# A change to a kernel

A Trainium2 kernel in raw Bass. Each change is traced through the code before it is run; then its result is given, and at the end why.

## The inputs

From the reference program:

~~~python
D_MODEL = 2048
BATCH = 1
SEQ = 256
DEPTH = 1
CHUNK = 64
Q_BLOCK = 128
MEM_LEN = 256
EPS = 1e-6
CONV_WIDTH = 1024
SHORT_CONV_K = 3
DIFF_HEADS = 8
DIFF_QK_DIM = 64
DIFF_V_DIM = 2 * DIFF_QK_DIM
DIFF_QK_WIDTH = DIFF_HEADS * 2 * DIFF_QK_DIM
DIFF_WIDTH = DIFF_HEADS * DIFF_V_DIM
CROSS_HEADS = 4
CROSS_HEAD_DIM = 256
CROSS_WIDTH = CROSS_HEADS * CROSS_HEAD_DIM
N_BRANCH = 3
D_FF = 5632
FFN_CONV_K = 3
IN_SPLITS = (CONV_WIDTH, CONV_WIDTH, CONV_WIDTH, DIFF_QK_WIDTH, DIFF_QK_WIDTH, DIFF_WIDTH, CROSS_WIDTH)
IN_WIDTH = sum(IN_SPLITS)
IN_OFFSETS = tuple(int(o) for o in np.cumsum(IN_SPLITS)[:-1])
kernel_name = "hybrid_gated_conv_diffattn_memxattn_block"
_drawn_inputs = setup_inputs
def setup_inputs(seed: int = 0) -> dict:
    key = jax.random.key(seed)
    ks = jax.random.split(key, 26)
    def nrm(k, shape, scale):
        return jax.random.normal(k, shape, jnp.float32) * scale
    def gain(k, shape):
        return 1.0 + 0.05 * jax.random.normal(k, shape, jnp.float32)
    L, D = DEPTH, D_MODEL
    return {
        "x": nrm(ks[0], (BATCH, SEQ, D), 1.0),
        "mem": nrm(ks[1], (BATCH, MEM_LEN, D), 1.0),
        "g_mix_pre": gain(ks[2], (L, D)),
        "w_in": nrm(ks[3], (L, D, IN_WIDTH), D ** -0.5),
        "w_gate": nrm(ks[4], (L, D, N_BRANCH * D), D ** -0.5),
        "b_gate": nrm(ks[5], (L, N_BRANCH * D), 0.02),
        "conv_w": nrm(ks[6], (L, SHORT_CONV_K, CONV_WIDTH), SHORT_CONV_K ** -0.5),
        "w_conv_out": nrm(ks[7], (L, CONV_WIDTH, D), CONV_WIDTH ** -0.5),
        "lambda_q1": nrm(ks[8], (L, DIFF_QK_DIM), 0.1),
        "lambda_k1": nrm(ks[9], (L, DIFF_QK_DIM), 0.1),
        "lambda_q2": nrm(ks[10], (L, DIFF_QK_DIM), 0.1),
        "lambda_k2": nrm(ks[11], (L, DIFF_QK_DIM), 0.1),
        "g_diff_sub": gain(ks[12], (L, DIFF_V_DIM)),
        "w_diff_out": nrm(ks[13], (L, DIFF_WIDTH, D), DIFF_WIDTH ** -0.5),
        "g_mem": gain(ks[14], (L, D)),
        "w_mem_kv": nrm(ks[15], (L, D, 2 * CROSS_WIDTH), D ** -0.5),
        "w_cross_out": nrm(ks[16], (L, CROSS_WIDTH, D), CROSS_WIDTH ** -0.5),
        "w_o": nrm(ks[17], (L, D, D), D ** -0.5),
        "g_mix_post": gain(ks[18], (L, D)),
        "g_ffn_pre": gain(ks[19], (L, D)),
        "w_up": nrm(ks[20], (L, D, 2 * D_FF), D ** -0.5),
        "ffn_conv_w": nrm(ks[21], (L, FFN_CONV_K, 2 * D_FF), FFN_CONV_K ** -0.5),
        "w_down": nrm(ks[22], (L, D_FF, D), D_FF ** -0.5),
        "g_ffn_post": gain(ks[23], (L, D)),
    }
def setup_inputs(seed=0):
    import zlib
    import numpy as np
    out = dict(_drawn_inputs(seed))
    spreads = {}
    factors = {'b_gate': 8.0, 'lambda_k1': 8.0, 'lambda_q2': 8.0, 'g_mem': 8.0}
    for name, (base, spread) in spreads.items():
        noise = np.random.default_rng([zlib.crc32(name.encode()), seed]).standard_normal(out[name].shape)
        drawn = base * np.exp(spread * noise) if base else spread * noise
        out[name] = __import__('jax').numpy.asarray(drawn.astype(out[name].dtype))
    for name, factor in factors.items():
        out[name] = (out[name] * factor).astype(out[name].dtype)
    return out
~~~

## The kernel

This version passes the check below. Parts that the changes do not touch are left out, as marked.

~~~python
from contextlib import ExitStack
import concourse.bass as bass
from concourse import mybir
F32 = mybir.dt.float32
F32R = mybir.dt.float32r
ALU = mybir.AluOpType
ACT = mybir.ActivationFunctionType
AX = mybir.AxisListType
P = 128
NT = 2
TOK = NT * P
CW = 512
BPC = CW // P
KB = 2
RING = 4
EPS = 1e-6
LAMBDA_INIT = 0.8 - 0.6 * 1.0
AHEAD = 1
def build_block_kernel(nc, x, mem, g_mix_pre, w_in, w_gate, b_gate, conv_w, w_conv_out,
                       lambda_q1, lambda_k1, lambda_q2, lambda_k2, g_diff_sub, w_diff_out,
                       g_mem, w_mem_kv, w_cross_out, w_o, g_mix_post,
                       g_ffn_pre, w_up, ffn_conv_w, w_down, g_ffn_post, out):
    D = x.shape[2]
    CONV = conv_w.shape[2]
    FF = w_down.shape[1]
    CROSS = w_cross_out.shape[1]
    DIFF = w_diff_out.shape[1]
    DH, DQK = 8, 64
    CH, CHD = 4, CROSS // 4
    DK = D // P
    HK = CONV // P
    FK = FF // P
    NCH = D // CW
    NUP = FF // CW
    GATE_OF = (0, 2, 1)
# ... lines 36 to 40 left out
    NP = len(proj)
    turned = [p for p in proj if p[0] in ("mk", "xq", "cv", "cb", "dq", "dk")]
    TI = {p: k for k, p in enumerate(turned)}
    X_PREP = [(1, 7), (2, 7), (3, 7), (4, 5)]
    CROSS_STEP = 7
    T_MERGE = len(turned)
    T_UP = T_MERGE + NCH
    CB = DK // KB
    OB = HK // KB
    DB = FK // KB
    DBV = -(-DB // RING) * RING
    SB = CB + OB
    N_BR = NP * CB
    N_O = N_BR + 3 * NCH * SB
    N_UP = N_O + NCH * CB
    N_DN = N_UP + 2 * NUP * CB
    E_BR = NP // 2
    E_O = E_BR + 3 * NCH
    E_UP = E_O + NCH // 2
    E_DN = E_UP + NUP
    with ExitStack() as ctx:
        def sem(name):
            return ctx.enter_context(nc.semaphore(name))
        K = 1024
        base = -(-nc.sbuf_base // 32) * 32
        CONST, CONST_SIZE = 48 * K, 3 * K + 512
        RA = CONST + CONST_SIZE
        RB = RA + 32 * K
        RD = RB + 32 * K
        RC = RD + 76 * K
        ctx.enter_context(nc.sbuf_tensor("arena", [P, (RC + 16 * K) // 4], F32))
        def at(name, offset, shape, dt=F32):
            return nc.alloc_sbuf_tensor_at(name, shape, dt, offset=base + offset)
        raw = [at(f"raw{s}", 4 * K * s, [P, KB, CW]) for s in range(RING)]
        w_hi = [at(f"w_hi{s}", 16 * K + 4 * K * s, [P, KB, CW], F32R) for s in range(RING)]
        w_lo = [at(f"w_lo{s}", 32 * K + 4 * K * s, [P, KB, CW], F32R) for s in range(RING)]
# ... lines 77 to 85 left out
        ident = const("ident", [P, P])
        NV = 2 * DK + 3 * HK + 1
        gmem_v = const("gmem_v", [P, DK])
# ... lines 89 to 95 left out
        sq_mem = const("sq_mem", [P, NT])
# ... lines 97 to 124 left out
        memT_hi = at("memT_hi", RB, [P, DK, TOK], F32R)
        memT_lo = at("memT_lo", RB + 16 * K, [P, DK, TOK], F32R)
# ... lines 127 to 132 left out
        mem_sb = at("mem_sb", RC, [P, NT, D])
# ... lines 134 to 174 left out
        down_junk = at("down_junk", RB + 104 * K, [P, CW])
        PS = ctx.enter_context(nc.psum_tensor("PS", [P, 8, CW], F32))
        ACC = [PS[:, 0:2, :], PS[:, 2:4, :]]
        TURN = PS[:, 4:6, :].rearrange("p b (c t) -> p (b c) t", t=TOK)
        SCORE = PS[:, 6:8, :]
        SCORE_T = PS[:, 6:8, :].rearrange("p b (c t) -> p (b c) t", t=TOK)
        mem_in = [sem(f"mem_in{g}") for g in range(NCH)]
        x_in = [sem(f"x_in{g}") for g in range(NCH)]
        gmem_in, vec_in, lam_in, up_rows_in = (sem(n) for n in ("gmem_in", "vec_in", "lam_in", "up_rows_in"))
        bias_in, xres_in, gpost_in, glast_in = (sem(n) for n in ("bias_in", "xres_in", "gpost_in", "glast_in"))
        raw_in = [sem(f"raw_in{s}") for s in range(RING)]
        stream_pace = sem("stream_pace")
        norm_pace = sem("norm_pace")
        hi_ready = sem("hi_ready")
        lo_ready = sem("lo_ready")
        block_done = sem("block_done")
        evacuated = [sem("evacuated0"), sem("evacuated1")]
        ident_ready, zero_ready, const_turned, const_ready = (sem(n) for n in ("ident_ready", "zero_ready", "const_turned", "const_ready"))
        prep_turned, prep_hi, prep_lo = (sem(n) for n in ("prep_turned", "prep_hi", "prep_lo"))
        squares = sem("squares")
        rms_ready = sem("rms_ready")
        rms_mean = sem("rms_mean")
        lam_mul, lam_dot, lam_e, lam_ready = (sem(n) for n in ("lam_mul", "lam_dot", "lam_e", "lam_ready"))
        turned_done = sem("turned_done")
        turned_read = sem("turned_read")
# ... lines 200 to 210 left out
        block = ctx.enter_context(nc.Block())
        def cols(w, k0, c0):
            return w[0, k0 * P:(k0 + KB) * P, bass.ds(c0, CW)].rearrange("(c p) n -> p c n", p=P)
        def down_landed(j, i):
            per_chunk = len(range(i % RING, DB, RING))
            return 4 * N_DN + 16 * (j * per_chunk + i // RING + 1)
        @block.sync
        def _(sp):
            def load(n, i, w, k0, c0):
                if not isinstance(n, int) or n + i >= RING:
                    sp.wait_ge(lo_ready, n + i - RING + 1)
                    if not isinstance(n, int):
                        sp.sem_inc(stream_pace, 1)
                sp.dma_start(raw[i % RING][:], cols(w, k0, c0)).then_inc(raw_in[i % RING], 16)
            def constants():
                for dst, src in ((vec_rows[0:DK, :], g_mix_pre[0].rearrange("(b p) -> b p", p=P)),
                                 (vec_rows[DK:2 * DK, :], g_ffn_pre[0].rearrange("(b p) -> b p", p=P)),
                                 (vec_rows[2 * DK:2 * DK + 3 * HK, :], conv_w[0].rearrange("k (b p) -> (k b) p", p=P)),
                                 (vec_rows[2 * DK + 3 * HK:NV, :], g_diff_sub)):
                    sp.dma_start(dst, src).then_inc(vec_in, 16)
                sp.dma_start(up_rows[0:2 * FK, :, :], ffn_conv_w[0].rearrange("k (b p) -> b k p", p=P)).then_inc(up_rows_in, 16)
                for n, l in enumerate((lambda_q1, lambda_k1, lambda_q2, lambda_k2)):
                    sp.dma_start(lam_rows[:, n, :], l[0].partition_broadcast(P)).then_inc(lam_in, 16)
            for c, (name, half) in enumerate(proj):
                for i in range(CB):
                    if c == 0 and i < NCH:
                        sp.dma_start(mem_sb[:, :, i * CW:(i + 1) * CW],
                                     mem[0, :, i * CW:(i + 1) * CW].rearrange("(t p) n -> p t n", p=P)).then_inc(mem_in[i], 16)
                    if name == "mk":
                        load(c * CB, i, w_mem_kv, i * KB, half * CW)
                    elif name == "mv":
                        load(c * CB, i, w_mem_kv, i * KB, CROSS + half * CW)
                    else:
                        load(c * CB, i, w_in, i * KB, in_cols[name] + half * CW)
                    if c == 0 and i == NCH - 1:
                        constants()
                    if c == 0 and i >= NCH:
                        g = i - NCH
                        sp.dma_start(x_sb[:, :, g * CW:(g + 1) * CW],
                                     x[0, :, g * CW:(g + 1) * CW].rearrange("(t p) n -> p t n", p=P)).then_inc(x_in[g], 16)
            def branch_step(r, j):
                q = NCH * r + j
                n = N_BR + SB * q
                for i in range(CB):
                    load(n, i, w_gate, i * KB, GATE_OF[r] * D + j * CW)
                    if r == 1 and isinstance(j, int) and i in (5, 7):
                        t = (5, 7).index(i)
                        sp.wait_ge(block_done, N_BR + SB * NCH)
                        sp.dma_start(x_res[:, t, :], x[0, t * P:(t + 1) * P, :]).then_inc(xres_in, 16)
                    if i == 4:
                        sp.wait_ge(evacuated[0], E_BR + q)
                        if not isinstance(q, int):
                            sp.sem_inc(stream_pace, 1)
                        sp.dma_start(bias_bc[:], b_gate[0, bass.ds(GATE_OF[r] * D + j * CW, CW)].partition_broadcast(P)).then_inc(bias_in, 16)
                for i in range(OB):
                    load(n, CB + i, (w_conv_out, w_cross_out, w_diff_out)[r], i * KB, j * CW)
            for r in range(3):
                branch_step(r, 0)
                if r == 2:
                    sp.wait_ge(block_done, N_BR + SB * 2 * NCH)
                    sp.dma_start(g_post[:], g_mix_post[0, :].partition_broadcast(P)).then_inc(gpost_in, 16)
                with sp.Fori(1, NCH) as j:
                    branch_step(r, j)
# ... lines 274 to 281 left out
            def down_chunk(j):
                for i in range(DB):
                    load(N_DN + DBV * j, i, w_down, i * KB, j * CW)
                    if i == 6 and isinstance(j, int):
                        sp.wait_ge(block_done, N_DN)
                        sp.dma_start(g_last[:], g_ffn_post[0, :].partition_broadcast(P)).then_inc(glast_in, 16)
# ... lines 288 to 304 left out
            def rms(dst, sums, width):
                nc.gpsimd.tensor_scalar(mean_sq[:], sums, 1.0 / width, EPS, ALU.mult, ALU.add).then_inc(rms_mean, 1)
                rms_count[0] += 1
                pool.wait_ge(rms_mean, rms_count[0])
                nc.gpsimd.tensor_tensor(dst, mean_sq[:], minus_half[:], ALU.pow).then_inc(rms_ready, 1)
                pool.wait_ge(rms_ready, rms_count[0])
# ... lines 311 to 337 left out
        def _(act):
# ... lines 339 to 341 left out
            nc.scalar.activation(table_warm[:], minus_half[:], ACT.Exp)
            def split(n, i, landed=None, inc=1):
                act.wait_ge(raw_in[i % RING], 4 * n + 16 * (i // RING + 1) if landed is None else landed)
                if not isinstance(n, int) or n + i >= RING:
                    act.wait_ge(block_done, n + i - RING + 1)
                nc.scalar.activation(w_hi[i % RING][:], raw[i % RING][:], ACT.Copy).then_inc(hi_ready, inc)
            def prepare(G, g, src, gains, dst):
                act.wait_ge(prep_turned, G + 1)
                for b in range(BPC):
                    last = nc.scalar.activation(dst[:, BPC * g + b, :], src[:, b, :], ACT.Copy,
                                                scale=gains[:, BPC * g + b:BPC * g + b + 1])
                    if b % KB == KB - 1:
                        last.then_inc(prep_hi, 1)
            def row_squares(n, src, dst, t):
                if n:
                    act.wait_ge(squares, n)
                nc.scalar.activation(junk_wide[:], src[:, t, :], ACT.Square, accum_out=dst[:, t:t + 1]).then_inc(squares, 1)
            def evacuate(c, n_end, dst, scale):
                act.wait_ge(block_done, n_end)
                for t in range(NT):
                    last = nc.scalar.activation(dst[:, t, :], ACC[c % 2][:, t, :], ACT.Copy, scale=scale[:, t:t + 1])
                last.then_inc(evacuated[c % 2], 1)
            def after_projection(c):
                name, half = proj[c]
                s = slice(half * CW, (half + 1) * CW)
                n_end = (c + 1) * CB
                if c == 0:
                    act.wait_ge(rms_ready, 1)
                if c == 4:
                    act.wait_ge(rms_ready, 2)
                if name == "mv":
                    evacuate(c, n_end, mv_tok[:, :, s], r_mem)
                elif name == "dv":
                    evacuate(c, n_end, v_tok[:, :, s], r_x)
                elif name == "cc":
                    if half:
                        act.wait_ge(evacuated[(c - 1) % 2], (c - 1) // 2 + 1)
                    evacuate(c, n_end, cc_sb, r_x)
                elif name != "cv":
                    if TI[proj[c]]:
                        act.wait_ge(turned_done, TI[proj[c]])
                    evacuate(c, n_end, stage, r_mem if name == "mk" else r_x)
            def first_tap(k, dst, taps):
                act.wait_ge(turned_done, k + 1)
                for b in range(BPC):
                    last = nc.scalar.activation(dst[:, b, :], TURN[:, b, :], ACT.Copy, scale=taps[b])
                last.then_inc(tap0, 1)
            def cross_exp(h):
                act.wait_ge(x_top, h + 1)
                for t in range(NT):
                    last = nc.scalar.activation(p_cross[:, t, :], PS[:, 6, t * TOK:(t + 1) * TOK], ACT.Exp,
                                                bias=neg_top[:, 0, t:t + 1], scale=CHD ** -0.5,
                                                accum_out=psum_e[:, 0, t:t + 1])
                last.then_inc(x_exp, 1)
            act.wait_ge(const_ready, 1)
            prepare(0, 0, TURN, gmem_v, memT_hi)
            for c, (name, half) in enumerate(proj):
                for i in range(CB):
                    split(c * CB, i)
                    if i == 3 and c:
                        after_projection(c - 1)
                    if c == 0 and i in (1, 3, 5):
                        g = (i + 1) // 2
                        prepare(g, g, (TURN, SCORE_T)[g % 2], gmem_v, memT_hi)
                    if c == 0 and i >= 6:
                        row_squares(i - 6, mem_sb, sq_mem, i - 6)
                    if (c, i) in X_PREP:
                        g = X_PREP.index((c, i))
                        if g == 0:
                            act.wait_ge(const_ready, 3)
                        prepare(NCH + g, g, SCORE_T, g_pre_v, hT_hi)
                    if c == 1 and i in (4, 5):
                        if i == 4:
                            for g in range(NCH):
                                act.wait_ge(x_in[g], 16)
                        row_squares(i - 2, x_sb, sq_x, i - 4)
                    if c == 1 and i == 6:
                        act.wait_ge(lam_dot, 1)
# ... lines 420 to 424 left out
                    if i == 6 and c and proj[c - 1][0] == "cb":
                        hp = proj[c - 1][1]
                        act.wait_ge(turned_read, TI[proj[c - 1]] + 1)
                        nc.scalar.activation(y_conv_hi[:, BPC * hp:BPC * (hp + 1), :], y_tmp[:], ACT.Copy).then_inc(yconv_hi, 1)
                    h = c - CROSS_STEP
                    if 0 <= h < CH:
                        if i == 4:
                            cross_exp(h)
                        if i == 7:
                            act.wait_ge(x_pT, h + 1)
                            nc.scalar.activation(p_crossT[:], PS[:, 7, :].rearrange("p (a b) -> p a b", a=NT), ACT.Copy).then_inc(x_pT_sb, 1)
                        if i == 7:
                            act.wait_ge(x_oT, h + 1)
                            nc.scalar.activation(y_cross_hi[:, 2 * h:2 * h + 2, :],
                                                 PS[:, 6, :].rearrange("p (a b) -> p a b", a=2), ACT.Copy).then_inc(x_hi, 1)
            def merge_hi(j):
                act.wait_ge(turned_done, T_MERGE + j + 1)
                nc.scalar.activation(mixT_hi[:, bass.ds(BPC * j, BPC), :], TURN, ACT.Copy, scale=0.5).then_inc(mix_hi, 1)
            def branch_step(r, j, jp):
                q = NCH * r + j
                n = N_BR + SB * q
                for i in range(SB):
                    split(n, i)
                    if i == 3 and isinstance(q, int) and q == 0:
                        after_projection(NP - 1)
                    if i == 5 and r == 2 and jp is not None:
                        merge_hi(jp)
                    if r < 2:
                        if i == 4:
                            act.wait_ge(d_top, q + 1)
                            for t, (s0, s1) in enumerate(((0, P), (P, 3 * P))):
                                for m in range(2):
                                    last = nc.scalar.activation(p_diff[:, m, s0:s1], SCORE[:, m, s0:s1], ACT.Exp,
                                                                bias=neg_top[:, t, m:m + 1], scale=DQK ** -0.5,
                                                                accum_out=psum_e[:, t, m:m + 1])
                            last.then_inc(d_exp, 1)
                        if i == 7:
                            act.wait_ge(d_aT, q + 1)
                            nc.scalar.activation(a_diffT[:], PS[:, 4, 0:3 * P], ACT.Copy).then_inc(d_aT_sb, 1)
                        if i == 8:
                            act.wait_ge(d_o, q + 1)
                            for t in range(NT):
                                last = nc.scalar.activation(o_diff[:, t, :], PS[:, 5, t * P:(t + 1) * P], ACT.Square,
                                                            accum_out=sq_o[:, t:t + 1])
                            last.then_inc(d_sq, 1)
                        if i == 11:
                            act.wait_ge(d_oT, q + 1)
                            nc.scalar.activation(y_diff_hi[:, bass.ds(q, 1), :], PS[:, 4, 0:TOK].rearrange("p (a t) -> p a t", a=1), ACT.Copy,
                                                 scale=g_sub[:, 0:1]).then_inc(d_hi, 1)
                    if i == 11:
                        act.wait_ge(evacuated[0], E_BR + q + 1)
                        act.wait_ge(evacuated[1], E_BR + q)
                        nc.scalar.activation(gate_tanh[:], gate_pre[:], ACT.Tanh, scale=0.5).then_inc(gate_ready, 1)
# ... lines 478 to 495 left out
            def up_evacuate(k, n_end, parity):
                act.wait_ge(turned_done, k)
                act.wait_ge(block_done, n_end)
                for t in range(NT):
                    last = nc.scalar.activation(up_stage[:, t, :], ACC[parity][:, t, :], ACT.Copy, scale=r_h2[:, t:t + 1])
                last.then_inc(evacuated[parity], 1)
            def up_first_tap(k, dst, blk):
                act.wait_ge(turned_done, k + 1)
                for b in range(BPC):
                    last = nc.scalar.activation(dst[:, b, :], TURN[:, b, :], ACT.Copy, scale=up_taps[:, 2, bass.ds(blk + b, 1)])
                last.then_inc(tap0, 1)
# ... lines 507 to 546 left out
            def down_squares(jp):
                act.wait_ge(block_done, N_DN + DBV * (jp + 1))
                for t in range(NT):
                    act.wait_ge(down_sq, AHEAD + NT * jp + t)
                    nc.scalar.activation(down_junk[:], PS[:, bass.ds(NT * jp + t, 1), :].rearrange("p a n -> p (a n)"), ACT.Square,
                                         accum_out=sq_part2[:, t, bass.ds(jp, 1)]).then_inc(down_sq, 1)
# ... lines 553 to 563 left out
        @block.vector
        def _(dve):
            def split(n, i, inc=1):
                dve.wait_ge(hi_ready, n + i + 1)
                nc.vector.tensor_tensor(w_lo[i % RING][:], raw[i % RING][:], w_hi[i % RING][:].bitcast(F32),
                                        ALU.subtract).then_inc(lo_ready, inc)
            def prepare(G, g, src, gains, hi, lo):
                for b in range(BPC):
                    kb = BPC * g + b
                    if b % KB == 0:
                        dve.wait_ge(prep_hi, 2 * G + b // KB + 1)
                    last = nc.vector.scalar_tensor_tensor(out=lo[:, kb, :], in0=src[:, b, :], scalar=gains[:, kb:kb + 1],
                                                          in1=hi[:, kb, :].bitcast(F32), op0=ALU.mult, op1=ALU.subtract)
                    if b % KB == KB - 1:
                        last.then_inc(prep_lo, 1)
            dve.sem_inc(prod_done, AHEAD)
            dve.sem_inc(act_lo_done, AHEAD)
            dve.wait_ge(const_turned, 1)
            nc.vector.tensor_copy(gmem_v[:], PS[:, 0, 0:DK]).then_inc(const_ready, 1)
            dve.wait_ge(const_ready, 1)
            prepare(0, 0, TURN, gmem_v, memT_hi, memT_lo)
            def constants():
                dve.wait_ge(const_turned, 2)
                nc.vector.tensor_copy(vecs[:], PS[:, 2, 0:NV]).then_inc(const_ready, 1)
                nc.vector.tensor_copy(up_taps[:], PS[:, 3, 0:6 * FK].rearrange("p (k b) -> p k b", k=3)).then_inc(const_ready, 1)
                dve.wait_ge(const_ready, 3)
                nc.vector.tensor_scalar(g_sub[:], vecs[:, NV - 1:NV], 1.0 - LAMBDA_INIT, None, ALU.mult).then_inc(const_ready, 1)
                dve.wait_ge(lam_in, 64)
                nc.vector.tensor_tensor(lam_prod[:], lam_rows[:, 0:4:2, :], lam_rows[:, 1:4:2, :], ALU.mult).then_inc(lam_mul, 1)
                dve.wait_ge(lam_mul, 1)
                nc.vector.tensor_reduce(lam_dots[:], lam_prod[:], AX.X, ALU.add).then_inc(lam_dot, 1)
# ... lines 595 to 605 left out
            def conv_count(k):
                if isinstance(k, int) and k < T_UP:
                    return [TI[("cv", 0)], TI[("cv", 1)]].index(k)
                return k - T_UP + 2
            def after_projection(c, i):
                name, half = proj[c]
                k = TI.get(proj[c])
                s = slice(half * BPC, (half + 1) * BPC)
                if i == 3 and name == "cv":
                    dve.wait_ge(turned_done, k)
                    dve.wait_ge(evacuated[(c - 1) % 2], (c - 1) // 2 + 1)
                    dve.wait_ge(block_done, (c + 1) * CB)
                    for t in range(NT):
                        last = nc.vector.scalar_tensor_tensor(out=stage[:, t, :], in0=ACC[c % 2][:, t, :], scalar=r_x[:, t:t + 1],
                                                              in1=cc_sb[:, t, :], op0=ALU.mult, op1=ALU.mult)
                    last.then_inc(evacuated[c % 2], 1)
                if i == 5 and name == "cv":
                    turned_conv(k, convT[:, s, :], lambda m, b: taps_v[:, m * HK + half * BPC + b:m * HK + half * BPC + b + 1])
                if i == 5 and name in ("mk", "xq", "dq", "dk"):
                    dve.wait_ge(turned_done, k + 1)
                    dst = {"mk": mkT, "xq": xqT, "dq": qT, "dk": kT}[name]
                    nc.vector.tensor_copy(dst[:, s, :], TURN).then_inc(turned_read, 1)
                if i == 5 and name == "cb":
                    dve.wait_ge(turned_done, k + 1)
                    if half == 0:
                        dve.wait_ge(turned_read, TI[("cv", 1)] + 1)
                    else:
                        dve.wait_ge(yconv_lo, 1)
                    nc.vector.tensor_tensor(y_tmp[:], TURN, convT[:, s, :], ALU.mult).then_inc(turned_read, 1)
                if i == 6 and name == "cb":
                    dve.wait_ge(yconv_hi, half + 1)
                    nc.vector.tensor_tensor(y_conv_lo[:, s, :], y_tmp[:], y_conv_hi[:, s, :].bitcast(F32),
                                            ALU.subtract).then_inc(yconv_lo, 1)
            for c, (name, half) in enumerate(proj):
                for i in range(CB):
                    split(c * CB, i)
                    if c:
                        after_projection(c - 1, i)
                    if c == 0 and i in (1, 3, 5):
                        g = (i + 1) // 2
                        prepare(g, g, (TURN, SCORE_T)[g % 2], gmem_v, memT_hi, memT_lo)
                    if c == 1 and i == 0:
                        constants()
                    if (c, i) in X_PREP:
                        g = X_PREP.index((c, i))
                        prepare(NCH + g, g, SCORE_T, g_pre_v, hT_hi, hT_lo)
                    if c == 2 and i == 0:
                        dve.wait_ge(lam_e, 1)
                        nc.vector.scalar_tensor_tensor(out=minus_lam[:], in0=lam_exp[:, 1:2], scalar=LAMBDA_INIT, in1=lam_exp[:, 0:1],
                                                       op0=ALU.subtract, op1=ALU.subtract).then_inc(lam_ready, 1)
                    h = c - CROSS_STEP
                    if 0 <= h < CH:
                        if i == 3:
# ... lines 659 to 663 left out
                            dve.wait_ge(x_max, h + 1)
                            nc.vector.tensor_scalar(neg_top[:, 0, :], top[:, 0, :], -CHD ** -0.5, None, ALU.mult).then_inc(x_top, 1)
                        if i == 5:
                            dve.wait_ge(x_exp, h + 1)
# ... lines 668 to 698 left out
            def branch_step(r, j, rp, jp):
                q = NCH * r + j
                n = N_BR + SB * q
                for i in range(SB):
                    split(n, i)
                    if i == 3 and rp is not None:
                        gate_product(rp, jp, q - 1)
                    if i == 5 and rp == 2:
                        merge_lo(jp)
                    if r < 2:
                        if i == 3:
                            dve.wait_ge(d_scores, q + 1)
                            nc.vector.memset(SCORE[0:64, :, 64:128], -1e37)
                            nc.vector.memset(SCORE[0:64, :, 320:384], -1e37).then_inc(d_mask, 1)
                            dve.wait_ge(d_mask, q + 1)
                            nc.vector.tensor_reduce(top[:, 0, :], SCORE[:, :, 0:P], AX.X, ALU.max)
                            nc.vector.tensor_reduce(top[:, 1, :], SCORE[:, :, P:3 * P], AX.X, ALU.max).then_inc(d_max, 1)
                            dve.wait_ge(d_max, q + 1)
                            nc.vector.tensor_scalar(neg_top[:], top[:], -DQK ** -0.5, None, ALU.mult).then_inc(d_top, 1)
                        if i == 5:
                            dve.wait_ge(d_exp, q + 1)
                            nc.vector.reciprocal(inv_e[:], psum_e[:]).then_inc(d_inv, 1)
                            dve.wait_ge(d_inv, 2 * q + 1)
                            nc.vector.tensor_scalar(lam_inv[:], inv_e[:, :, 1], minus_lam[:, 0:1], None, ALU.mult).then_inc(d_inv, 1)
                            dve.wait_ge(d_inv, 2 * q + 2)
                            for t, (s0, s1) in enumerate(((0, P), (P, 3 * P))):
                                last = nc.vector.tensor_scalar(p_diff[:, 1, s0:s1], p_diff[:, 1, s0:s1], lam_inv[:, t:t + 1], None, ALU.mult)
                            last.then_inc(d_scaled, 1)
                            dve.wait_ge(d_scaled, q + 1)
                            for t, (s0, s1) in enumerate(((0, P), (P, 3 * P))):
                                last = nc.vector.scalar_tensor_tensor(out=a_diff[:, s0:s1], in0=p_diff[:, 0, s0:s1], scalar=inv_e[:, t, 0:1],
                                                                      in1=p_diff[:, 1, s0:s1], op0=ALU.mult, op1=ALU.add)
                            last.then_inc(d_a, 1)
                        if i == 9:
                            dve.wait_ge(d_r, q + 1)
                            for t in range(NT):
                                last = nc.vector.tensor_scalar(o_diff[:, t, :], PS[:, 5, t * P:(t + 1) * P], r_o[:, t:t + 1], None, ALU.mult)
                            last.then_inc(d_on, 1)
                    if i == 11:
                        dve.wait_ge(block_done, n + CB)
                        dve.wait_ge(bias_in, 16 * (q + 1))
                        if rp is not None:
                            dve.wait_ge(gate_ready, q)
                        for t in range(NT):
                            last = nc.vector.scalar_tensor_tensor(out=gate_pre[:, t, :], in0=ACC[0][:, t, :], scalar=r_x[:, t:t + 1],
                                                                  in1=bias_bc[:], op0=ALU.mult, op1=ALU.add)
                        last.then_inc(evacuated[0], 1)
                    if r < 2 and i == 11:
                        dve.wait_ge(d_hi, q + 1)
                        nc.vector.scalar_tensor_tensor(out=y_diff_lo[:, bass.ds(q, 1), :].rearrange("p a t -> p (a t)"), in0=PS[:, 4, 0:TOK],
                                                       scalar=g_sub[:, 0:1],
                                                       in1=y_diff_hi[:, bass.ds(q, 1), :].bitcast(F32).rearrange("p a t -> p (a t)"),
                                                       op0=ALU.mult, op1=ALU.subtract).then_inc(d_lo, 1)
# ... lines 752 to 844 left out
            for g in range(NCH):
                s = slice(g * CW, (g + 1) * CW)
                for t in range(NT):
                    nc.vector.scalar_tensor_tensor(out=y_down[:, t, s], in0=y_down[:, t, s], scalar=r_out[:, t:t + 1],
                                                   in1=x_res[:, t, s], op0=ALU.mult, op1=ALU.add).then_inc(out_ready, 1)
        @block.tensor
        def _(pe):
            def multiply(n, i, nblk, hi, lo, acc, inc=1):
                pe.wait_ge(lo_ready, n + i + 1)
                for c in range(KB):
                    k = KB * i + c
                    first, last_k = k == 0, k == KB * nblk - 1
                    for t in range(NT):
                        s = slice(t * P, (t + 1) * P)
                        o = acc(t)
                        a_hi, a_lo, b_hi, b_lo = hi[:, k, s], lo[:, k, s], w_hi[i % RING][:, c, :], w_lo[i % RING][:, c, :]
                        nc.tensor.matmul(o, a_hi, b_hi, start=first, stop=False)
                        nc.tensor.matmul(o, a_hi, b_lo, start=False, stop=False)
                        last = nc.tensor.matmul(o, a_lo, b_hi, start=False, stop=last_k)
                last.then_inc(block_done, inc)
            def turn(src, dst, signal):
                for t in range(NT):
                    for b in range(BPC):
                        last = nc.tensor.transpose(dst[:, b, t * P:(t + 1) * P], src[:, t, b * P:(b + 1) * P], ident[:])
                last.then_inc(signal, 1)
            pe.wait_ge(ident_ready, 1)
            pe.wait_ge(gmem_in, 16)
            nc.tensor.transpose(PS[:, 0, 0:DK], gmem_rows[0:DK, :], ident[0:DK, 0:DK]).then_inc(const_turned, 1)
            def turn_memory(g):
                if g >= 2:
                    pe.wait_ge(prep_lo, 2 * (g - 1))
                pe.wait_ge(mem_in[g], 16)
                turn(mem_sb[:, :, g * CW:(g + 1) * CW], (TURN, SCORE_T)[g % 2], prep_turned)
            def turn_constants():
                pe.wait_ge(vec_in, 64)
                pe.wait_ge(up_rows_in, 16)
                nc.tensor.transpose(PS[:, 2, 0:NV], vec_rows[0:NV, :], ident[0:NV, 0:NV])
                for k in range(3):
                    last = nc.tensor.transpose(PS[:, 3, k * 2 * FK:(k + 1) * 2 * FK], up_rows[0:2 * FK, k, :], ident[0:2 * FK, 0:2 * FK])
                last.then_inc(const_turned, 1)
            turn_memory(0)
            turn_memory(1)
            pe.wait_ge(const_ready, 1)
            for c, (name, half) in enumerate(proj):
                acc = ACC[c % 2]
                if c >= 2:
                    pe.wait_ge(evacuated[c % 2], c // 2)
                elif c == 1:
                    pe.wait_ge(const_ready, 3)
                on_mem = name in ("mk", "mv")
                for i in range(CB):
                    if c == 0 or c == NCH:
                        pe.wait_ge(prep_lo, (0 if c == 0 else 2 * NCH) + i + 1)
                    multiply(c * CB, i, CB, memT_hi if on_mem else hT_hi, memT_lo if on_mem else hT_lo, lambda t: acc[:, t, :])
                    if i == 1 and c and proj[c - 1] in TI:
                        k = TI[proj[c - 1]]
                        pe.wait_ge(evacuated[(c - 1) % 2], (c - 1) // 2 + 1)
                        if k:
                            pe.wait_ge(turned_read, k)
                        turn(stage, TURN, turned_done)
                    if c == 0 and i in (0, 2):
                        turn_memory(2 + i // 2)
                    if c == 0 and i == CB - 1:
                        turn_constants()
                    if (c, i + 4) in X_PREP:
                        g = X_PREP.index((c, i + 4))
                        pe.wait_ge(x_in[g], 16)
                        pe.wait_ge(prep_lo, 2 * (NCH + g))
                        turn(x_sb[:, :, g * CW:(g + 1) * CW], SCORE_T, prep_turned)
                    h = c - CROSS_STEP
# ... lines 915 to 939 left out
            def turn_merged(k):
                pe.wait_ge(gated_sum, k - T_MERGE + NCH + 1)
                pe.wait_ge(turned_read, k)
                turn(stage, TURN, turned_done)
            def branch_step(r, j, jp):
                q = NCH * r + j
                n = N_BR + SB * q
                pe.wait_ge(evacuated[0], E_BR + q)
                for i in range(SB):
                    if i < CB:
                        multiply(n, i, CB, hT_hi, hT_lo, lambda t: ACC[0][:, t, :])
                    else:
                        if i == CB:
                            pe.wait_ge(evacuated[1], E_BR + q)
                            pe.wait_ge(*((yconv_lo, 2), (x_lo, CH), (d_lo, DH))[r])
                        y_hi, y_lo = ((y_conv_hi, y_conv_lo), (y_cross_hi, y_cross_lo), (y_diff_hi, y_diff_lo))[r]
                        multiply_out(n, i, y_hi, y_lo)
                    if i == 1 and r == 2 and jp is not None:
                        turn_merged(T_MERGE + jp)
                    if r < 2:
                        if i == 0:
                            pe.wait_ge(d_qk, q + 1)
                            for m in range(2):
                                s = slice(m * DQK, (m + 1) * DQK)
                                nc.tensor.matmul(PS[:, 6 + m, 0:P], qk_head[s, 0, 0:P], qk_head[s, 1, 0:P], start=True, stop=True)
                                last = nc.tensor.matmul(PS[:, 6 + m, P:3 * P], qk_head[s, 0, P:2 * P], qk_head[s, 1, :], start=True, stop=True)
                            last.then_inc(d_scores, 1)
                        if i == 3:
                            pe.wait_ge(d_a, q + 1)
                            for b in range(3):
                                last = nc.tensor.transpose(PS[:, 4, b * P:(b + 1) * P], a_diff[:, b * P:(b + 1) * P], ident[:])
                            last.then_inc(d_aT, 1)
                        if i == 4:
                            pe.wait_ge(d_aT_sb, q + 1)
                            if isinstance(q, int) and q == 0:
                                pe.wait_ge(evacuated[1], E_BR)
                            v0, v1 = (v_tok[:, kb, bass.ds(q * P, P)] for kb in range(2))
                            nc.tensor.matmul(PS[:, 5, 0:P], a_diffT[:, 0:P], v0, start=True, stop=True)
                            nc.tensor.matmul(PS[:, 5, P:2 * P], a_diffT[:, P:2 * P], v0, start=True, stop=False)
                            nc.tensor.matmul(PS[:, 5, P:2 * P], a_diffT[:, 2 * P:3 * P], v1, start=False, stop=True).then_inc(d_o, 1)
                        if i == 7:
                            pe.wait_ge(d_on, q + 1)
                            for t in range(NT):
                                last = nc.tensor.transpose(PS[:, 4, t * P:(t + 1) * P], o_diff[:, t, :], ident[:])
                            last.then_inc(d_oT, 1)
# ... lines 985 to 1008 left out
            def up_turn(k, parity, count):
                pe.wait_ge(evacuated[parity], count)
                pe.wait_ge(turned_read, k)
                turn(up_stage, TURN, turned_done)
# ... lines 1013 to 1048 left out
_INS = ['x', 'mem', 'g_mix_pre', 'w_in', 'w_gate', 'b_gate', 'conv_w', 'w_conv_out', 'lambda_q1', 'lambda_k1',
        'lambda_q2', 'lambda_k2', 'g_diff_sub', 'w_diff_out', 'g_mem', 'w_mem_kv', 'w_cross_out', 'w_o',
        'g_mix_post', 'g_ffn_pre', 'w_up', 'ffn_conv_w', 'w_down', 'g_ffn_post']
def kernel(**inputs):
# ... lines 1053 to 1058 left out
    for name in _INS:
        a = _np.ascontiguousarray(inputs[name])
        arrays[f"in_{name}_dram"] = a
        args.append(nc.dram_tensor(f"in_{name}_dram", a.shape, _mybir.dt.from_np(a.dtype), kind="ExternalInput").ap())
    out = nc.dram_tensor("out_0_dram", inputs["x"].shape, _mybir.dt.float32, kind="ExternalOutput").ap()
# ... lines 1064 to 1067 left out
~~~

## The check

Each version is built for the chip and then run in the instruction-level simulator with its race detector on. The run must end, and the outputs must be finite and agree with the reference within bounds. A version can fail by a data race, a semaphore race, a deadlock, NaN or inf, wrong values, a read of memory that it has not written, or a refusal by the build. The simulator fills memory that was never written with NaN and refuses most reads of bytes that still belong to an earlier tile.

## Change 1, to the kernel above

~~~diff
--- before.py
+++ after.py
@@ -16,6 +16,7 @@
 EPS = 1e-6
 LAMBDA_INIT = 0.8 - 0.6 * 1.0
 AHEAD = 1
+WARM = 8
 def build_block_kernel(nc, x, mem, g_mix_pre, w_in, w_gate, b_gate, conv_w, w_conv_out,
                        lambda_q1, lambda_k1, lambda_q2, lambda_k2, g_diff_sub, w_diff_out,
                        g_mem, w_mem_kv, w_cross_out, w_o, g_mix_post,
@@ -178,7 +179,9 @@
         TURN = PS[:, 4:6, :].rearrange("p b (c t) -> p (b c) t", t=TOK)
         SCORE = PS[:, 6:8, :]
         SCORE_T = PS[:, 6:8, :].rearrange("p b (c t) -> p (b c) t", t=TOK)
-        mem_in = [sem(f"mem_in{g}") for g in range(NCH)]
+        MEM_T = [PS[:, 4 + b, :].rearrange("p (c t) -> p c t", t=TOK) for b in range(4)]
+        mem_in = [sem(f"mem_in{p}") for p in range(CB)]
+        first_raw = sem("first_raw")
         x_in = [sem(f"x_in{g}") for g in range(NCH)]
         gmem_in, vec_in, lam_in, up_rows_in = (sem(n) for n in ("gmem_in", "vec_in", "lam_in", "up_rows_in"))
         bias_in, xres_in, gpost_in, glast_in = (sem(n) for n in ("bias_in", "xres_in", "gpost_in", "glast_in"))
@@ -190,6 +193,9 @@
         block_done = sem("block_done")
         evacuated = [sem("evacuated0"), sem("evacuated1")]
         ident_ready, zero_ready, const_turned, const_ready = (sem(n) for n in ("ident_ready", "zero_ready", "const_turned", "const_ready"))
+        mem_turned = sem("mem_turned")
+        first_hi = sem("first_hi")
+        first_lo = sem("first_lo")
         prep_turned, prep_hi, prep_lo = (sem(n) for n in ("prep_turned", "prep_hi", "prep_lo"))
         squares = sem("squares")
         rms_ready = sem("rms_ready")
@@ -222,6 +228,13 @@
                     if not isinstance(n, int):
                         sp.sem_inc(stream_pace, 1)
                 sp.dma_start(raw[i % RING][:], cols(w, k0, c0)).then_inc(raw_in[i % RING], 16)
+            def mem_piece(p):
+                cs = slice(p * KB * P, (p + 1) * KB * P)
+                sp.dma_start(mem_sb[:, :, cs], mem[0, :, cs].rearrange("(t p) n -> p t n", p=P)).then_inc(mem_in[p], 16)
+            def first_block():
+                w = cols(w_mem_kv, 0, CROSS)
+                sp.dma_start(raw[0][:, 0, :], w[:, 0, :]).then_inc(first_raw, 16)
+                sp.dma_start(raw[0][:, 1:KB, :], w[:, 1:KB, :]).then_inc(raw_in[0], 16)
             def constants():
                 for dst, src in ((vec_rows[0:DK, :], g_mix_pre[0].rearrange("(b p) -> b p", p=P)),
                                  (vec_rows[DK:2 * DK, :], g_ffn_pre[0].rearrange("(b p) -> b p", p=P)),
@@ -233,10 +246,11 @@
                     sp.dma_start(lam_rows[:, n, :], l[0].partition_broadcast(P)).then_inc(lam_in, 16)
             for c, (name, half) in enumerate(proj):
                 for i in range(CB):
-                    if c == 0 and i < NCH:
-                        sp.dma_start(mem_sb[:, :, i * CW:(i + 1) * CW],
-                                     mem[0, :, i * CW:(i + 1) * CW].rearrange("(t p) n -> p t n", p=P)).then_inc(mem_in[i], 16)
-                    if name == "mk":
+                    if c == 0:
+                        mem_piece(i)
+                    if c == 0 and i == 0:
+                        first_block()
+                    elif name == "mk":
                         load(c * CB, i, w_mem_kv, i * KB, half * CW)
                     elif name == "mv":
                         load(c * CB, i, w_mem_kv, i * KB, CROSS + half * CW)
@@ -244,8 +258,8 @@
                         load(c * CB, i, w_in, i * KB, in_cols[name] + half * CW)
                     if c == 0 and i == NCH - 1:
                         constants()
-                    if c == 0 and i >= NCH:
-                        g = i - NCH
+                    if c == 1 and i < NCH:
+                        g = i
                         sp.dma_start(x_sb[:, :, g * CW:(g + 1) * CW],
                                      x[0, :, g * CW:(g + 1) * CW].rearrange("(t p) n -> p t n", p=P)).then_inc(x_in[g], 16)
             def branch_step(r, j):
@@ -345,8 +359,22 @@
                 if not isinstance(n, int) or n + i >= RING:
                     act.wait_ge(block_done, n + i - RING + 1)
                 nc.scalar.activation(w_hi[i % RING][:], raw[i % RING][:], ACT.Copy).then_inc(hi_ready, inc)
+            def memory_tile(k):
+                return nc.scalar.activation(memT_hi[:, k, :], MEM_T[k // KB % 4][:, k % KB, :], ACT.Copy, scale=gmem_v[:, k:k + 1])
+            def prepare_memory(p):
+                act.wait_ge(mem_turned, p + 1)
+                memory_tile(KB * p)
+                memory_tile(KB * p + 1).then_inc(prep_hi, 1)
+            def first_block():
+                act.wait_ge(mem_turned, 1)
+                memory_tile(0).then_inc(first_hi, 1)
+                act.wait_ge(first_raw, 16)
+                nc.scalar.activation(w_hi[0][:, 0, :], raw[0][:, 0, :], ACT.Copy).then_inc(first_hi, 1)
+                memory_tile(1).then_inc(prep_hi, 1)
+                act.wait_ge(raw_in[0], 16)
+                nc.scalar.activation(w_hi[0][:, 1, :], raw[0][:, 1, :], ACT.Copy).then_inc(hi_ready, 1)
             def prepare(G, g, src, gains, dst):
-                act.wait_ge(prep_turned, G + 1)
+                act.wait_ge(prep_turned, G - NCH + 1)
                 for b in range(BPC):
                     last = nc.scalar.activation(dst[:, BPC * g + b, :], src[:, b, :], ACT.Copy,
                                                 scale=gains[:, BPC * g + b:BPC * g + b + 1])
@@ -394,23 +422,23 @@
                                                 accum_out=psum_e[:, 0, t:t + 1])
                 last.then_inc(x_exp, 1)
             act.wait_ge(const_ready, 1)
-            prepare(0, 0, TURN, gmem_v, memT_hi)
+            first_block()
             for c, (name, half) in enumerate(proj):
                 for i in range(CB):
-                    split(c * CB, i)
+                    if c or i:
+                        split(c * CB, i)
+                    if c == 0 and i + 1 < CB:
+                        prepare_memory(i + 1)
                     if i == 3 and c:
                         after_projection(c - 1)
-                    if c == 0 and i in (1, 3, 5):
-                        g = (i + 1) // 2
-                        prepare(g, g, (TURN, SCORE_T)[g % 2], gmem_v, memT_hi)
-                    if c == 0 and i >= 6:
-                        row_squares(i - 6, mem_sb, sq_mem, i - 6)
+                    if c == 1 and i < NT:
+                        row_squares(i, mem_sb, sq_mem, i)
                     if (c, i) in X_PREP:
                         g = X_PREP.index((c, i))
                         if g == 0:
                             act.wait_ge(const_ready, 3)
                         prepare(NCH + g, g, SCORE_T, g_pre_v, hT_hi)
-                    if c == 1 and i in (4, 5):
+                    if c == 2 and i in (4, 5):
                         if i == 4:
                             for g in range(NCH):
                                 act.wait_ge(x_in[g], 16)
@@ -567,6 +595,22 @@
                 dve.wait_ge(hi_ready, n + i + 1)
                 nc.vector.tensor_tensor(w_lo[i % RING][:], raw[i % RING][:], w_hi[i % RING][:].bitcast(F32),
                                         ALU.subtract).then_inc(lo_ready, inc)
+            def memory_tile(k):
+                return nc.vector.scalar_tensor_tensor(out=memT_lo[:, k, :], in0=MEM_T[k // KB % 4][:, k % KB, :], scalar=gmem_v[:, k:k + 1],
+                                                      in1=memT_hi[:, k, :].bitcast(F32), op0=ALU.mult, op1=ALU.subtract)
+            def prepare_memory(p):
+                dve.wait_ge(prep_hi, p + 1)
+                memory_tile(KB * p)
+                memory_tile(KB * p + 1).then_inc(prep_lo, 1)
+            def first_block():
+                dve.wait_ge(first_hi, 1)
+                memory_tile(0).then_inc(first_lo, 1)
+                dve.wait_ge(first_hi, 2)
+                nc.vector.tensor_tensor(w_lo[0][:, 0, :], raw[0][:, 0, :], w_hi[0][:, 0, :].bitcast(F32), ALU.subtract).then_inc(first_lo, 1)
+                dve.wait_ge(prep_hi, 1)
+                memory_tile(1).then_inc(prep_lo, 1)
+                dve.wait_ge(hi_ready, 1)
+                nc.vector.tensor_tensor(w_lo[0][:, 1, :], raw[0][:, 1, :], w_hi[0][:, 1, :].bitcast(F32), ALU.subtract).then_inc(lo_ready, 1)
             def prepare(G, g, src, gains, hi, lo):
                 for b in range(BPC):
                     kb = BPC * g + b
@@ -581,7 +625,7 @@
             dve.wait_ge(const_turned, 1)
             nc.vector.tensor_copy(gmem_v[:], PS[:, 0, 0:DK]).then_inc(const_ready, 1)
             dve.wait_ge(const_ready, 1)
-            prepare(0, 0, TURN, gmem_v, memT_hi, memT_lo)
+            first_block()
             def constants():
                 dve.wait_ge(const_turned, 2)
                 nc.vector.tensor_copy(vecs[:], PS[:, 2, 0:NV]).then_inc(const_ready, 1)
@@ -638,12 +682,12 @@
                                             ALU.subtract).then_inc(yconv_lo, 1)
             for c, (name, half) in enumerate(proj):
                 for i in range(CB):
-                    split(c * CB, i)
+                    if c or i:
+                        split(c * CB, i)
                     if c:
                         after_projection(c - 1, i)
-                    if c == 0 and i in (1, 3, 5):
-                        g = (i + 1) // 2
-                        prepare(g, g, (TURN, SCORE_T)[g % 2], gmem_v, memT_hi, memT_lo)
+                    if c == 0 and i + 1 < CB:
+                        prepare_memory(i + 1)
                     if c == 1 and i == 0:
                         constants()
                     if (c, i) in X_PREP:
@@ -862,19 +906,43 @@
                         nc.tensor.matmul(o, a_hi, b_lo, start=False, stop=False)
                         last = nc.tensor.matmul(o, a_lo, b_hi, start=False, stop=last_k)
                 last.then_inc(block_done, inc)
+            def warm(count):
+                for _ in range(count):
+                    nc.tensor.matmul(PS[:, 3, 0:P], ident[:], ident[:], start=True, stop=True)
             def turn(src, dst, signal):
                 for t in range(NT):
                     for b in range(BPC):
                         last = nc.tensor.transpose(dst[:, b, t * P:(t + 1) * P], src[:, t, b * P:(b + 1) * P], ident[:])
                 last.then_inc(signal, 1)
             pe.wait_ge(ident_ready, 1)
+            warm(WARM)
             pe.wait_ge(gmem_in, 16)
             nc.tensor.transpose(PS[:, 0, 0:DK], gmem_rows[0:DK, :], ident[0:DK, 0:DK]).then_inc(const_turned, 1)
-            def turn_memory(g):
-                if g >= 2:
-                    pe.wait_ge(prep_lo, 2 * (g - 1))
-                pe.wait_ge(mem_in[g], 16)
-                turn(mem_sb[:, :, g * CW:(g + 1) * CW], (TURN, SCORE_T)[g % 2], prep_turned)
+            def turn_memory(p):
+                if p >= 4:
+                    pe.wait_ge(prep_lo, p - 3)
+                pe.wait_ge(mem_in[p], 16)
+                for t in range(NT):
+                    for k in range(KB):
+                        c0 = (KB * p + k) * P
+                        last = nc.tensor.transpose(MEM_T[p % 4][:, k, t * P:(t + 1) * P], mem_sb[:, t, c0:c0 + P], ident[:])
+                last.then_inc(mem_turned, 1)
+            def first_block():
+                for c in range(KB):
+                    if c == 0:
+                        pe.wait_ge(first_lo, 2)
+                    else:
+                        pe.wait_ge(prep_lo, 1)
+                        pe.wait_ge(lo_ready, 1)
+                    for t in range(NT):
+                        s = slice(t * P, (t + 1) * P)
+                        o = ACC[0][:, t, :]
+                        nc.tensor.matmul(o, memT_hi[:, c, s], w_hi[0][:, c, :], start=c == 0, stop=False)
+                        nc.tensor.matmul(o, memT_hi[:, c, s], w_lo[0][:, c, :], start=False, stop=False)
+                        last = nc.tensor.matmul(o, memT_lo[:, c, s], w_hi[0][:, c, :], start=False, stop=False)
+                    if c == 0:
+                        turn_memory(1)
+                last.then_inc(block_done, 1)
             def turn_constants():
                 pe.wait_ge(vec_in, 64)
                 pe.wait_ge(up_rows_in, 16)
@@ -883,7 +951,7 @@
                     last = nc.tensor.transpose(PS[:, 3, k * 2 * FK:(k + 1) * 2 * FK], up_rows[0:2 * FK, k, :], ident[0:2 * FK, 0:2 * FK])
                 last.then_inc(const_turned, 1)
             turn_memory(0)
-            turn_memory(1)
+            warm(WARM)
             pe.wait_ge(const_ready, 1)
             for c, (name, half) in enumerate(proj):
                 acc = ACC[c % 2]
@@ -893,6 +961,11 @@
                     pe.wait_ge(const_ready, 3)
                 on_mem = name in ("mk", "mv")
                 for i in range(CB):
+                    if c == 0 and 0 < i < CB - 1:
+                        turn_memory(i + 1)
+                    if c == 0 and i == 0:
+                        first_block()
+                        continue
                     if c == 0 or c == NCH:
                         pe.wait_ge(prep_lo, (0 if c == 0 else 2 * NCH) + i + 1)
                     multiply(c * CB, i, CB, memT_hi if on_mem else hT_hi, memT_lo if on_mem else hT_lo, lambda t: acc[:, t, :])
@@ -902,8 +975,6 @@
                         if k:
                             pe.wait_ge(turned_read, k)
                         turn(stage, TURN, turned_done)
-                    if c == 0 and i in (0, 2):
-                        turn_memory(2 + i // 2)
                     if c == 0 and i == CB - 1:
                         turn_constants()
                     if (c, i + 4) in X_PREP:
~~~

### Trace

1. Hunks in the diff's order.
- `WARM = 8` is added.
- `MEM_T` views PSUM banks 4..7, each as [P, 2, 256]. `mem_in` becomes 8 semaphores. New semaphores are `first_raw`, `mem_turned`, `first_hi` and `first_lo`.
- SP: memory arrives in 8 pieces. Block 0 is split into two DMAs (`first_raw`, `raw_in[0]`). The x loads move from c=0, i=4..7 to c=1, i=0..3.
- ACT: `memory_tile`, `prepare_memory` and `first_block` are added. `prepare` waits `G - NCH + 1`. Memory squares move to c=1, i=0,1 and x squares to c=2, i=4,5.
- DVE: the matching low parts.
- PE: `warm` writes bank 3. `turn_memory` works per piece, and `first_block` is split by c.

2. Do the split DMAs break the raw counts? `raw[0][:, 0, :]` gives `first_raw` 16 and `raw[0][:, 1:KB, :]` gives `raw_in[0]` 16. At i=4 ACT waits raw_in[0] >= 16*(1+1) = 32, which is the first DMA's 16 plus the reload's 16. At c=1, i=0 the wait is 4*8+16 = 48, the third increment. The counts fit. Each DMA is read only after its own full 16, as the Trainium skill's DMA page requires.

3. Is `first_block` fetching the right weights? It reads `w_mem_kv` at column CROSS, which is "mv", half 0. The `proj` list is left out, so proj[0] cannot be confirmed. Its first four entries do use memory (`c == NCH` switches to x preparation). Nothing printed contradicts "mv" first.

4. Reuse of slot 0. SP reloads raw[0] at i=4 after lo_ready >= 1. That increment is on DVE's subtraction of column block 1, behind waits on first_hi 2 and hi_ready 1, so both ACT reads have ended. DVE is strict FIFO. ACT rewrites w_hi[0] at i=4 after block_done 1, attached to the last matmul of c=1 in PE `first_block`. Matmuls complete in program order by the tensor page, so both halves are released.

5. First trip. PE turns piece 0 into bank 4: mem_turned 1. ACT writes memT_hi[0] (first_hi 1), w_hi block 0 (first_hi 2), memT_hi[1] (prep_hi 1) and w_hi block 1 (hi_ready 1). DVE answers first_lo 1, first_lo 2, prep_lo 1, lo_ready 1. PE runs c=0 after first_lo 2, turns piece 1 into bank 5, then runs c=1 after prep_lo 1 and lo_ready 1. Each operand is written before its first read. `start=c == 0` is set once per bank 0 and 1, with no stop; the group ends at i=7, k=15.

6. Middle and last trips. ACT at i=0 prepares piece 1 (mem_turned 2). PE at i=1 turns piece 2 before waiting prep_lo 2, already supplied by piece 1. At i=3 PE turns piece 4 into bank 4 after prep_lo 1. At i=6 it turns piece 7 into bank 7 after prep_lo 4, which releases piece 3. ACT at i=6 prepares piece 7, and PE at i=7 waits prep_lo 8. Could ACT's split at i=4 block this? It wants block_done 1, while PE can deliver blocks 1..3 with pieces already prepared. No cycle appears.

7. Totals handed to x preparation. Eight pieces give prep_hi 8 and prep_lo 8, as four groups of two did. G=4 waits prep_hi 9 and 10 and needs prep_turned 1, matching `G - NCH + 1`. PE writes SCORE_T for g=0 only after prep_lo 8, so banks 6 and 7 are free. TURN's banks 4 and 5 are covered by prep_lo 6.

8. Do the warm matmuls disturb anything? Both batches write bank 3, columns 0..127, after ident_ready. Later constants and ACC[1] reuse bank 3 on the same PE queue. DVE reads bank 3 after const_turned 2. At 128 output columns the instruction is within a bank, and no partial sum is open there. Harmless.

9. Squares. The calls have n = 0, 1 at c=1 and n = 2, 3 at c=2, so `squares` still rises 1..4 and junk_wide writes are ordered. ACT reaches the memory rows after mem_turned 8, behind every mem_in wait. Projection 0 is evacuated at c=1, i=3, after both squares; projection 4 at c=5, after the x squares. x_sb is still transposed at c=4, i=1, so it must survive to c=2. The addresses of x_sb and junk_wide are left out, as are Pool's waits. Whether junk_wide shares bytes with newly written hT cannot be decided here.

10. Bank use inside `first_block`. ACT's `memory_tile(1)` reads bank 4 without waiting first_lo 1, while DVE's `memory_tile(0)` reads the same bank after first_hi 1. No semaphore orders them. The PSUM page says even simultaneous reads by ACT and DVE collide in one bank and quadrant. How close are they? Between its two tile reads ACT waits `first_raw` and copies 512 elements: about 186 + 0.833*512 = 613 ns. DVE's 256-element PSUM read is about (120+256)/0.96 = 392 ns, starting at first_hi 1. In modelled time DVE finishes first, unless DVE is late. DVE has only the gmem_v copy before this, and ACT itself waits that copy through const_ready 1. The bytes are only read, so no value race exists; the bank hazard is separated by duration, not by a semaphore.

11. In the ordinary pieces does that overlap return? ACT's piece p+1 is in another bank than DVE's piece p, and bank 4 returns only after PE's prep_lo wait. This closes.

12. Space and legality: no SBUF buffer is added. The eight extra semaphores are small against the 256 on the core, of which some are reserved. ACT and DVE read fp32 PSUM, and DVE takes one PSUM tensor input. Squares and all new operands stay within their shapes.

13. Weighing: counts, slots and data order all close. The riskiest new access is ACT's `memory_tile(1)` beside DVE's read of bank 4. It is separated by the `first_raw` wait and the intervening w_hi copy rather than by a semaphore, so a bank conflict is the leading alternative. The forecast is that the version passes, with moderate confidence.

Verdict before the run: it passes the check (chance of passing: 62 in 100).

### Result

The version failed with a data race.

~~~text
PsumBankConflict: PSUM bank conflict (core 0): DVE READ(PS) and the earlier Activation READ(PS) both use PSUM bank 4, partitions 0-31, and nothing orders them: the earlier instruction is Activation instruction #5 and engine DVE is only synchronized with Activation instructions through #3.
Prior Instruction I-1469 : ACT Activation out=[dt.float32r@memT_hi_96_set+256:[[4096, 128], [1, 256]]] in=[dt.float32@PS_set+2304:[[4096, 128], [1, 256]], 0, dt.float32@gmem_v_62_set+1:[[16, 128], [1, 1]], 0] func=ActivationFunctionType.Copy  update:S[prep_hi]++1
Current Instruction I-3224 : DVE TensorScalarPtr wait:S[first_hi]>=1 out=[dt.float32r@memT_lo_97_set:[[4096, 128], [1, 256]]] in=[dt.float32@PS_set+2048:[[4096, 128], [1, 256]], dt.float32@gmem_v_62_set:[[16, 128], [1, 1]], dt.float32@memT_hi_96_set:[[4096, 128], [1, 256]]] op0=AluOpType.mult reverse0=False op1=AluOpType.subtract reverse1=False apply_transpose=False is_tensor_scalar_addr=False is_scalar_tensor_tensor=True is_tensor_tensor_scan=False negate_second_output=False  update:S[first_lo]++1
~~~

## Trying a fix

Step 10 found this pair: I-1469 is ACT's `memory_tile(1)`, I-3224 DVE's `memory_tile(0)`, both on bank 4. DVE's wait reaches only Activation #3, not #5. Order is needed, not duration; `first_lo` already marks the DVE read's end, so ACT must wait for it.

~~~diff
--- before.py
+++ after.py
@@ -371,4 +371,5 @@
                 act.wait_ge(first_raw, 16)
                 nc.scalar.activation(w_hi[0][:, 0, :], raw[0][:, 0, :], ACT.Copy).then_inc(first_hi, 1)
+                act.wait_ge(first_lo, 1)
                 memory_tile(1).then_inc(prep_hi, 1)
                 act.wait_ge(raw_in[0], 16)
~~~

The wait puts DVE's first bank 4 read before ACT's second, and `prep_hi` already orders DVE's second behind that. No cycle arises: DVE's first increment needs only `first_hi` 1, which ACT has given. The uncounted `first_lo` increment follows the counted one on DVE. Later pieces use separate banks or `prep_lo`. The remaining risk is a hidden second fault, such as the moved squares' left-out buffer addresses. Chance of passing: 83 in 100.

The patched version passed the check.

The run confirms that `act.wait_ge(first_lo, 1)` cures the conflict and that no second fault shows in the check, though the patched version was not run on a chip. The split of block 0 by `c` stays. ACT's read of tile 1, and what ACT does after it, now waits for DVE's read of tile 0; its `w_hi[0][:, 0, :]` copy may still overlap that read. The forecast's remark on buffer addresses rests on left-out lines.

## Why change 1 failed

The deciding rule is on the Trainium skill's PSUM page: two engines in one bank and quadrant at once collide, read against read included, even at disjoint columns, so a semaphore has to guard the bank. In the passing kernel `prep_hi` rose only after both tiles of a pair, which fill one bank, so DVE started once ACT had left it.

An actual overlap on a chip normally raises error 1004, and the colliding readers mostly get wrong data, near the edge of the overlap even without the error. By the trace's estimates a given run may escape. Chip outcome: not run.

The trace in hindsight. Step 10 found the exact pair and the right rule, then closed it wrongly: "the bank hazard is separated by duration, not by a semaphore". It assumed that estimated durations count as order, while the check runs a race detector and the PSUM page asks for a semaphore guard by bank and quadrant. "The bytes are only read, so no value race exists" also misleads: that page measures wrong data for colliding readers.

The printed code settled it beforehand: `dve.wait_ge(first_hi, 1)` covers only ACT's tile 0, and no ACT line of the failing version waits for `first_lo`. Step 13 then ranked this certain lack of ordering as a mere alternative and forecast a pass. Step 11's closure for ordinary pieces holds, and the patched version passed without touching them. The 613 and 392 ns figures are recounted correctly.

To carry over. When the signals around a PSUM bank change, for example when one over a pair of tiles is split per tile, check that semaphores order every two accesses by different engines to the same bank and quadrant, reads of disjoint columns included. Estimated durations are no ordering.
